# A change to a kernel

A Trainium2 kernel in raw Bass. Each change is traced through the code before it is run; then its result is given, and at the end why.

## The inputs

From the reference program:

~~~python
D_MODEL = 1024
BATCH = 1
SEQ = 128
DEPTH = 2
DEC_BATCH = 1
DEC_SEQ = 512
PAST_LEN = 128
GRID_W = 64
N_EVEN = (DEPTH + 1) // 2
N_ODD = DEPTH // 2
EPS = 1e-6
MIX_W = D_MODEL
FNET_W = MIX_W // 2
FNET_GROUPS = 4
FNET_GW = FNET_W // FNET_GROUPS
CONV_W = MIX_W // 2
CONV_HEADS = 8
SHORT_CONV_K = 3
EVEN_IN = FNET_W + 3 * CONV_W
SSM_INNER = 2 * D_MODEL
SSM_HEADDIM = 64
SSM_HEADS = SSM_INNER // SSM_HEADDIM
SSM_GROUPS = 8
SSM_STATE = 128
SSM_CONV_K = 3
SSM_CHUNK = 128
SSM_CONV_DIM = SSM_INNER + 2 * SSM_GROUPS * SSM_STATE
SSM_IN = SSM_INNER + SSM_CONV_DIM + 2 * SSM_HEADS
PEER_HEADS = 8
PEER_NKEYS = 128
PEER_EXPERTS = PEER_NKEYS * PEER_NKEYS
PEER_TOPK = 16
PEER_DKEY = 256
PEER_BLOCK = 128
kernel_name = "hybrid_fnet_shortconv_ssd_peer_diffusion_step"
~~~

The reference program's inputs, by name, type and shape:

~~~text
x_prompt: float32 [1, 128, 1024]
x_sample: float32 [1, 512, 1024]
c: float32 [1, 1024]
state_ssd_fwd: float32 [1, 1, 32, 64, 128]
state_ssd_bwd: float32 [1, 1, 32, 64, 128]
c_ctx: float32 [1024]
adaln_w: float32 [2, 1024, 6144]
adaln_b: float32 [2, 6144]
norm_mix: float32 [2, 1024]
norm_ffn: float32 [2, 1024]
norm_final: float32 [1024]
even_w_in: float32 [1, 1024, 2048]
even_conv_w: float32 [1, 3, 512]
even_w_out: float32 [1, 1024, 1024]
ssd_w_in: float32 [1, 1024, 6208]
ssd_conv_w: float32 [1, 3, 4096]
ssd_conv_b: float32 [1, 4096]
ssd_dt_bias: float32 [1, 2, 32]
ssd_a_log: float32 [1, 2, 32]
ssd_d: float32 [1, 32]
ssd_norm_w: float32 [1, 2048]
ssd_w_out: float32 [1, 2048, 1024]
peer_w_q: float32 [2, 1024, 2048]
peer_keys: float32 [2, 8, 2, 128, 128]
peer_u: float32 [2, 16384, 1024]
peer_v: float32 [2, 16384, 1024]
~~~

## The kernel

This version passes the check below. Parts that the changes do not touch are left out, as marked.

~~~python
import concourse.bass as bass
from concourse import mybir
from contextlib import ExitStack, contextmanager
F32 = mybir.dt.float32
F32R = mybir.dt.float32r
U32 = mybir.dt.uint32
ALU = mybir.AluOpType
ACT = mybir.ActivationFunctionType
AX = mybir.AxisListType
P = 128
D_MODEL = 1024
NCH = D_MODEL // P
SAMPLE, PROMPT = 512, 128
TOK = SAMPLE + PROMPT
TILES = TOK // P
HALF_TOK = TOK // 2
HALVES = (slice(0, HALF_TOK), slice(HALF_TOK, TOK))
# ... lines 18 to 21 left out
DEPTH = 2
GRID_W = 64
EPS = 1e-6
MODS = 6
# ... lines 26 to 38 left out
DENSE = 448
SPARSE = TOK - DENSE
HALF = P // 2
SPARSE_AT = (SAMPLE, SAMPLE - P)
SPARSE_TILES = len(SPARSE_AT)
# ... lines 44 to 51 left out
SLOTS = 8
HALF_RING = SLOTS // 2
NEG = -3.0e38
SH1, SC1, G1, SH2, SC2, G2 = range(MODS)
N_ADALN = MODS * NCH
N_FIRST = 2 * NCH
N_EVEN_IN = EVEN_IN // P
N_EVEN_OUT = NCH
N_WQ = 2048 // P
# ... lines 61 to 73 left out
COL_AT, NCOLS = {}, 0
# ... lines 75 to 83 left out
LE, LT, GE, GT, ONES, IDENT = range(6)
class Steps:
    def __init__(self, sem):
        self.sem, self.base, self.k = sem, 0, 0
    def did(self, ins):
        self.k += 1
        return ins.then_inc(self.sem, 1)
    def settle(self, eng):
        eng.wait_ge(self.sem, self.base + self.k)
# ... lines 93 to 100 left out
def bcast(ap, axis, n):
    v = ap.unsqueeze(axis)
    shape = list(v.shape)
    shape[axis] = n
    return v.broadcast_to(shape)
class Units:
    def __init__(self, by_token, ids, sgate, half_ids, half_gate, acc, raw, weight):
        self.by_token, self.all_ids, self.all_gates = by_token, ids, sgate
        self.half_ids, self.half_gate, self.accs = half_ids, half_gate, [acc, None]
        self.raw, self.weight = raw, weight
# ... lines 111 to 124 left out
def unit_jobs():
    dots, adds, stages = 0, 0, []
# ... lines 127 to 130 left out
        stages.append([job for pair in zip(d[:both], a[:both]) for job in pair] + d[both:] + a[both:])
        dots, adds = dots + n_dots, adds + n_adds
    return stages
def hybrid_trunk(nc, stream, keys, wdt, xin, cols_d, rows_d, masks_d, dft_d, state_in, cond_rows, ada_rows, u0, u1, v0, v1, norm_w_rows, y_out, state_out,
                 gates_dram, hidden_dram, x_park):
    ctx = ExitStack()
    with ctx:
        def sb(name, shape, dt=F32, into=ctx):
            return into.enter_context(nc.sbuf_tensor(name, shape, dt))
        def pb(name, cols=512, into=ctx):
            return into.enter_context(nc.psum_tensor(name, [P, cols], F32))
        def sem(name, into=ctx):
            return ctx.enter_context(nc.semaphore(name))
        xT = sb("xT", [P, NCH, TOK])
        ring = sb("ring", [P, SLOTS, 1024])
        cols = sb("cols", [P, NCOLS])
        rows = sb("rows", [P, NROWS])
        masks = sb("masks", [P, 6, P])
        mods_of = [sb(f"mods{layer}", [P, N_ADALN, 2]) for layer in range(DEPTH)]
        scale_mix = [sb(f"scale_mix{layer}", [P, NCH, 2]) for layer in range(DEPTH)]
        scale_ffn = [sb(f"scale_ffn{layer}", [P, NCH, 2]) for layer in range(DEPTH)]
        eps = sb("eps", [P, 1])
        def col(name, a=0, b=None):
            at, n = COL_AT[name]
            return cols[:, at + a:at + (n if b is None else b)]
# ... lines 156 to 158 left out
        half_loaded = [sem(f"half_loaded{k}") for k in range(2)]
        blocks_used = sem("blocks_used")
        consts_loaded = sem("consts_loaded")
        x_loaded = sem("x_loaded")
        dve_steps = Steps(sem("dve_steps"))
        act_steps = Steps(sem("act_steps"))
        pool_steps = Steps(sem("pool_steps"))
        at = [0]
        def take(n):
            first = at[0]
            at[0] += n
            return first
        def load_half(sp, k, block):
            sp.dma_start(ring[:, k * HALF_RING:(k + 1) * HALF_RING, :],
                         stream[bass.ds(block, HALF_RING)].rearrange("b p n -> p b n")).then_inc(half_loaded[k], 16)
        def feed(sp, first, n):
            last = min(first + n + SLOTS, N_BLOCKS) - SLOTS
            if last == first:
                return
            with sp.Fori(0, (last - first) // SLOTS) as i:
                for k in range(2):
                    sp.wait_ge(blocks_used, i * SLOTS + (first + (k + 1) * HALF_RING))
                    load_half(sp, k, i * SLOTS + (first + SLOTS + k * HALF_RING))
        def loaded(pe, s, round_):
            if s % HALF_RING == 0:
                pe.wait_ge(half_loaded[s // HALF_RING], round_ * 16 + 16)
        N_BLOCKS = stream.shape[0]
        def pair_matmul(out_s, out_p, lhsT, rhs, c, start, stop):
            nc.tensor.matmul(out_s, lhsT=lhsT, rhs=rhs[:, c, 0:SAMPLE], start=start, stop=stop)
            return nc.tensor.matmul(out_p, lhsT=lhsT, rhs=rhs[:, c, SAMPLE:TOK], start=start, stop=stop)
        norm_sems = [sem("norm_" + n) for n in ("squared", "summed", "rooted", "scaled", "modulated", "flipped")]
# ... lines 190 to 214 stand in the diff
                            nc.scalar.activation(sq[:, c % 2, :], xT[:, c, :], ACT.Square).then_inc(squared, 1)
                        act.wait_ge(summed, before + NCH)
                        nc.scalar.activation(rms[:, 0:SAMPLE], sum_s[:, :], ACT.Sqrt, bias=eps[:, :],
                                             scale=1.0 / D_MODEL).then_inc(rooted, 1)
                        nc.scalar.activation(rms[:, SAMPLE:TOK], sum_p[:, 0:PROMPT], ACT.Sqrt, bias=eps[:, :],
                                             scale=1.0 / D_MODEL).then_inc(rooted, 1)
# ... lines 221 to 246 stand in the diff
                            pe.wait_ge(squared, before + c + 1)
                            nc.tensor.matmul(sum_s[:, :], lhsT=masks[:, ONES, :], rhs=sq[:, c % 2, 0:SAMPLE],
# ... lines 249 to 280 stand in the diff
        def adaln_scale(layer, comp):
            dst, w = ((scale_mix, "norm_mix") if comp == SC1 else (scale_ffn, "norm_ffn"))
# ... lines 283 to 324 stand in the diff
                    last = nc.tensor.matmul(out, lhsT=w, rhs=rhs[:, c, part, cols_],
                                            start=start and n == 0, stop=stop and n == 2)
            return last
        PAIRS_IN = 2
# ... lines 329 to 343 stand in the diff
                    crow = sb(f"crow{tag}", [P, 2, D_MODEL], into=ph)
                    rows_in = sb(f"ada_in{tag}", [P, PAIRS_IN, 2, D_MODEL], into=ph)
                    junk = sb(f"ada_junk{tag}", [P, 2, D_MODEL], into=ph)
                    cond_in, cond_silu, ada_dotted, ada_biased, *pair_in = side_sems
                    uses, rows_before = side_done
                    side_done[:] = uses + 1, rows_before + n_side
                    dots_before, rounds_before = 2 * rows_before, rows_before // (2 * PAIRS_IN)
                    per = n_side // n_blocks
                    begin_row = lo - N_FIRST if layer == 0 else N_ADALN - N_FIRST + lo
# ... lines 353 to 360 stand in the diff
                                sp.wait_ge(ada_dotted, dots_before + 4 * (p - PAIRS_IN + 1))
                            sp.dma_start(rows_in[:, p % PAIRS_IN, :, :],
                                         ada_rows[begin_row + 2 * p:begin_row + 2 * p + 2].rearrange("b p n -> p b n"))\
                              .then_inc(pair_in[p % PAIRS_IN], 16)
                        sp.dma_start(crow[:, :, :], cond_rows).then_inc(cond_in, 16)
                        pairs = n_side // 2
                        ahead = min(PAIRS_IN, pairs)
                        for p in range(ahead):
                            load_pair(p)
                        for s in range(n_blocks):
                            while ahead < pairs and 2 * (ahead - PAIRS_IN + 1) <= per * (s + 1):
                                load_pair(ahead)
                                ahead += 1
# ... lines 374 to 398 stand in the diff
                                nc.gpsimd.tensor_tensor(wide[:, s % 2, 1, :], ring[:, s, :], wide[:, s % 2, 0, :].bitcast(F32),
# ... lines 400 to 405 stand in the diff
                                for s in range(o * each, (o + 1) * each):
                                    pe.wait_ge(blocks_used, i * SLOTS + (first + s + 1))
                                    for c in range(NCH):
                                        cc = (s - o * each) * NCH + c
                                        last = split_matmuls([b[:, 0:w] for b, w in zip(ps[o % 2], widths)],
                                                             wide[:, s % 2, 0, c * P:(c + 1) * P],
                                                             wide[:, s % 2, 1, c * P:(c + 1) * P], moving, cc,
                                                             cc == 0, cc == chunks - 1)
                                    last.then_inc(wide_used, 1)
# ... lines 415 to 420 stand in the diff
                                for e in range(o * per, (o + 1) * per):
                                    p, at_ = e // 2, rows_in[:, e // 2 % PAIRS_IN, e % 2, :]
                                    dve.wait_ge(pair_in[p % PAIRS_IN], (rounds_before + p // PAIRS_IN + 1) * 16)
                                    if e >= 2:
# ... lines 425 to 429 left out
                                dve.wait_ge(wide_used, o + 3)
                                evacuate(o, ps[o % 2]).then_inc(pair_free, 1)
                            dve.wait_ge(ada_dotted, dots_before + 2 * n_side)
                            to, bias = adaln_bias(layer, lo, hi)
                            nc.vector.tensor_tensor(to, to, bias, ALU.add).then_inc(ada_biased, 1)
                            dve.wait_ge(ada_biased, uses + 1)
# ... lines 436 to 439 left out
                        with dve.Fori(0, n_blocks // SLOTS) as i:
                            for o in range(per_round):
                                dve.wait_ge(wide_used, i * SLOTS + ((o + 1) * each + 2))
                                evacuate(i * per_round + o, ps[o % 2]).then_inc(pair_free, 1)
        def copy_halves(dst, halves=HALVES):
            def f(m, ps):
                for part, bank in zip(halves, ps):
                    last = nc.vector.tensor_copy(dst[:, bass.ds(m, 1), part].rearrange("p a t -> p (a t)"),
                                                 bank[:, 0:part.stop - part.start])
                return last
            return f
# ... lines 451 to 460 left out
        def split_into(dst, src, n):
            his = sem(f"his_{src.name}")
            with nc.Block() as block:
                @block.scalar
                def _(act):
                    for c in range(n):
                        nc.scalar.activation(dst[:, c, 0, :], src[:, c, :], ACT.Copy).then_inc(his, 1)
                @block.vector
                def _(dve):
                    for c in range(n):
                        dve.wait_ge(his, c + 1)
                        nc.vector.tensor_tensor(dst[:, c, 1, :], src[:, c, :], dst[:, c, 0, :].bitcast(F32), ALU.subtract)
        with nc.Block() as block:
            @block.sync
            def _(sp):
                sp.dma_start(cols[:, :], cols_d).then_inc(consts_loaded, 16)
                sp.dma_start(rows[:, :], rows_d).then_inc(consts_loaded, 16)
                sp.dma_start(masks[:, :, :], masks_d).then_inc(consts_loaded, 16)
# ... lines 479 to 485 stand in the diff
        def even_mixer():
            with ExitStack() as ph:
# ... lines 488 to 496 stand in the diff
                cos_t = dft[:, 0:2048].rearrange("p (t u) -> p t u", u=SAMPLE)
                sin_t = dft[:, 2048:4096].rearrange("p (t u) -> p t u", u=SAMPLE)
                both_c = dft[:, 4096:4096 + 256]
                cos_p, sin_p = dft[:, 4352:4480], dft[:, 4480:4608]
                by_c = sb("by_c", [P, TILES, GROUPS, 2 * P], into=between)
                PADDED = 8 * (GRID_W + 2) + PROMPT + 2
# ... lines 503 to 508 left out
                chan_done, chan_used, pos_done, pos_free = (sem(n) for n in ("chan_done", "chan_used", "pos_done", "pos_free"))
                with nc.Block() as block:
                    @block.sync
                    def _(sp):
                        sp.dma_start(dft[:, :], dft_d).then_inc(dft_loaded, 16)
# ... lines 514 to 574 left out
                project_split("even_out", N_EVEN_OUT, [(y2, part) for part in HALVES], add_gated_halves(G1, 0),
                              side=(1, 0, N_FIRST))
# ... lines 577 to 601 left out
        slot_landed = [sem(f"slot_landed{j}") for j in range(max(LENT_SLOTS + LATE_SLOTS, V_SLOTS))]
# ... lines 603 to 611 left out
        def peer(layer):
# ... lines 613 to 616 left out
                    def _(sp):
                        for s in peer_sems.values():
                            sp.sem_clear(s)
            with ExitStack() as sparse_life:
                by_token = sb(f"by_token{tag}", [P, SPARSE_TILES, D_MODEL], into=sparse_life)
# ... lines 622 to 627 left out
                units = Units(by_token, ids, sgate, half_ids, half_gate, acc, raw, weight)
                with ExitStack() as h_life:
                    h2 = sb(f"h2{tag}", [P, NCH, 2, DENSE], F32R, into=h_life)
                    idT = sb(f"idT{tag}", [P, 3, DENSE], into=h_life)
                    with ExitStack() as ph:
                        qT = sb(f"qT{tag}", [P, N_WQ, TOK], into=ph)
# ... lines 634 to 643 stand in the diff
                values(layer, tag, units)
        def top_keys(layer, tag, ph, h2, qT, keysT, idT, units):
            first = take(EARLY)
            H2 = 2 * PEER_HEADS
# ... lines 648 to 661 left out
            wide = sb(f"wide_early{tag}", [P, 2, 2, 1024], F32R, into=ph)
            gelu = sb(f"gelu_early{tag}", [P, 2, DENSE], into=ph)
            ps = [pb(f"pk{tag}{j}", into=ph) for j in range(3)]
# ... lines 665 to 895 left out
            def __init__(self, layer, stage, slots):
                self.layer, self.jobs, self.slots = layer, STAGE_JOBS[stage], slots
                self.first = sum(len(STAGE_JOBS[n]) for n in range(stage))
                self.target = []
                for k in range(len(self.jobs)):
                    landed_count[k % len(slots)] += 1
                    self.target.append(16 * landed_count[k % len(slots)])
# ... lines 903 to 973 left out
                    def _(pool):
                        for k in range(len(rows_in.jobs)):
                            rows_in.fetch(pool, units, k, jobs_done)
# ... lines 977 to 1105 left out
                    def _(pool):
                        for k in range(len(rows_in.jobs)):
                            rows_in.fetch(pool, units, k, jobs_done)
# ... lines 1109 to 1206 left out
                squares = sb("squares", [P, TILES, 4], into=ph)
# ... lines 1208 to 1239 left out
                        def _(sp):
                            sp.dma_start(wdt_s[:, 0:NCH, :], wdt).then_inc(wdt_loaded, 16)
# ... lines 1242 to 1258 left out
                        def _(act):
                            nc.scalar.activation(negA[:, :], row("a_log"), ACT.Exp).then_inc(dt_act, 1)
                            act.wait_ge(dt_act, 2)
                            nc.scalar.activation(t2[:, :, :], t2[:, :, :], ACT.Exp).then_inc(dt_act, 1)
                            act.wait_ge(dt_act, 4)
                            nc.scalar.activation(t3[:, :, :], t1[:, :, :], ACT.Ln).then_inc(dt_act, 1)
                            act.wait_ge(dec_done, 1)
                            for at_ in (IN_F, OUT_F, IN_B, OUT_B, ALL_F, ALL_B):
                                nc.scalar.activation(decay[:, :, at_:at_ + HEADS], tiles_of(at_), ACT.Exp).then_inc(dec_exp, 1)
# ... lines 1268 to 1298 left out
        def scan_groups(Y, hT, first, dt, dA, decay, state_w):
# ... lines 1300 to 1305 left out
            with ExitStack() as ph:
# ... lines 1307 to 1320 left out
                SF = sb("SF", [P, SAMPLE_TILES, GW], into=ph)
                SB = sb("SB", [P, SAMPLE_TILES, GW], into=ph)
# ... lines 1323 to 1344 left out
                with nc.Block() as block:
                    @block.sync
                    def _(sp):
                        feed(sp, first, N_SSD)
# ... lines 1349 to 1500 left out
                    def _(dve):
# ... lines 1502 to 1518 left out
                        def body(n, j, last_group):
# ... lines 1520 to 1528 left out
                            def carry(k):
# ... lines 1530 to 1539 left out
                                src, dst = (SF[:, t, :], SF[:, t + 1, :]) if d == 0 else (SB[:, t, :], SB[:, t - 1, :])
# ... lines 1541 to 1604 left out
        def gate_by_z(Y, hT, squares):
            first = take(N_Z)
            with ExitStack() as ph:
                h2 = sb("h_z", [P, NCH, 2, TOK], F32R, into=ph)
                split_into(h2, hT, NCH)
                wide = sb("wide_z", [P, 2, 2, 1024], F32R, into=ph)
# ... lines 1611 to 1613 left out
                ps = [pb(f"pz{t}", into=ph) for t in range(TILES)]
                his_done, wide_used, z_done, z_out, gated, w_in = (
# ... lines 1616 to 1618 left out
                    def _(sp):
                        sp.dma_start(w_row[:, :], norm_w_rows).then_inc(w_in, 16)
                        feed(sp, first, N_Z)
# ... lines 1622 to 1672 left out
                    def _(pool):
                        with pool.Fori(0, N_Z // SLOTS) as r:
                            for s in range(SLOTS):
                                pool.wait_ge(his_done, r * SLOTS + (s + 1))
                                nc.gpsimd.tensor_tensor(wide[:, s % 2, 1, :], ring[:, s, :], wide[:, s % 2, 0, :].bitcast(F32),
                                                        ALU.subtract).then_inc(blocks_used, 1)
# ... lines 1679 to 1694 left out
        def norm_y(Y, squares, y2):
            with ExitStack() as ph:
                ss = sb("ss", [P, TILES], into=ph)
                roots = sb("roots", [P, TILES, P], into=ph)
                BANKS = 4
                ps = [pb(f"pyt{j}", into=ph) for j in range(BANKS)]
                summed, rooted, spread, turned, his_out, los_out = (
                    sem("y_" + n) for n in ("summed", "rooted", "spread", "turned", "his_out", "los_out"))
                quarter = lambda k, part: y2[:, 4 * (k % 4):4 * (k % 4) + 4, part, (k // 4) * P:(k // 4 + 1) * P]
                by_block = lambda k: ps[k % BANKS][:, :].rearrange("p (b t) -> p b t", b=4)
                with nc.Block() as block:
                    @block.vector
                    def _(dve):
                        v = nc.vector
                        v.tensor_reduce(ss[:, :], squares[:, :, :], AX.X, ALU.add).then_inc(summed, 1)
                        dve.wait_ge(rooted, 1)
                        dve_steps.did(v.reciprocal(ss[:, :], ss[:, :]))
                        dve_steps.settle(dve)
                        for t in range(TILES):
                            v.tensor_scalar(roots[:, t, :], masks[:, IDENT, :], ss[:, t:t + 1], None, ALU.mult).then_inc(spread, 1)
                        for k in range(4 * TILES):
                            dve.wait_ge(his_out, k + 1)
                            v.tensor_tensor(quarter(k, 1), by_block(k), quarter(k, 0).bitcast(F32), ALU.subtract).then_inc(los_out, 1)
                    @block.scalar
                    def _(act):
                        act.wait_ge(summed, 1)
                        nc.scalar.activation(ss[:, :], ss[:, :], ACT.Sqrt, bias=eps[:, :], scale=1.0 / SSM_INNER).then_inc(rooted, 1)
                        for k in range(4 * TILES):
                            act.wait_ge(turned, k + 1)
                            nc.scalar.activation(quarter(k, 0), by_block(k), ACT.Copy).then_inc(his_out, 1)
                    @block.tensor
                    def _(pe):
                        for k in range(4 * TILES):
# ... lines 1728 to 1731 left out
                            for q in range(4):
                                last = nc.tensor.matmul(ps[k % BANKS][:, q * P:(q + 1) * P],
                                                        lhsT=Y[:, t, (4 * b + q) * P:(4 * b + q + 1) * P],
                                                        rhs=roots[:, t, :], start=True, stop=True)
                            last.then_inc(turned, 1)
        def scale_of(t):
# ... lines 1738 to 1744 stand in the diff
                lambda layer=layer: peer(layer),
            ]
        for stage in stages:
            stage()
        yT_out = sb("yT_out", [P, NCH, TOK])
        norm_modulate("last", yT_out, lambda c, k: col("norm_final", c, c + 1), None)
        stored = sem("stored")
        with nc.Block() as block:
            @block.sync
            def _(sp):
                sp.dma_start(y_out, yT_out[:, :, :]).then_inc(stored, 16)
                sp.wait_ge(stored, 16)
def kernel(**inputs):
# ... lines 1758 to 1761 left out
    def chunks(v):
# ... lines 1763 to 1786 left out
    cond = np.stack([a["c"][0], a["c_ctx"]], axis=1).reshape(NCH, P, 2).transpose(1, 0, 2).reshape(P, 2 * NCH)
# ... lines 1788 to 1799 left out
    masks = np.stack([k <= l, k < l, k >= l, k > l, k >= 0 * l, k == l], axis=1).astype(f32)
# ... lines 1801 to 1820 left out
    x_park = nc.dram_tensor("x_park", (P, NCH, TOK), F32, kind="Internal").ap()
# ... lines 1822 to 1827 left out
~~~

## The check

Each version is built for the chip and then run in the instruction-level simulator with its race detector on. The run must end, and the outputs must be finite and agree with the reference within bounds. A version can fail by a data race, a semaphore race, a deadlock, NaN or inf, wrong values, a read of memory that it has not written, or a refusal by the build. The simulator fills memory that was never written with NaN and refuses most reads of bytes that still belong to an earlier tile. The race detector takes semaphore waits and drains, with what follows from them, as order. Queue order serves between TensorE's matmuls and transposes, except in the row-tile case below; on another engine it does not order a compute instruction's write after an earlier compute instruction's read, whatever the distance. It also counts as data races, when nothing orders them, two engines on one PSUM bank and 32-partition quadrant, reads included; two matmuls from different row tiles of one tiling mode into one bank and quadrant; and two Pool instructions in which different Q7 cores both read or both write the same 16 partitions, the cores being counted from each operand's start partition. A wait on an engine's compute instruction covers its earlier compute instructions. Most reads of SBUF or PSUM bytes last written under another tensor's name are refused, padding included.

## Change 1, to the kernel above

~~~diff
--- before.py
+++ after.py
@@ -190,25 +190,18 @@
         norms_done, flips_done = [0], [0]
         halves_turned, half_copied = sem("halves_turned"), sem("half_copied")
         x_parked, x_back = sem("x_parked"), sem("x_back")
-        def norm_modulate(tag, dst, scale, shift, split=None, by_token=None, after_load=False):
+        def norm_modulate(tag, dst, scale, shift):
             with ExitStack() as ph:
                 sq = sb(f"sq{tag}", [P, 2, TOK], into=ph)
                 rms = sb(f"rms{tag}", [P, TOK], into=ph)
-                whole = sb(f"whole{tag}", [P, NCH, TOK], into=ph) if split else dst
                 sum_s, sum_p = pb(f"sums{tag}", into=ph), pb(f"sump{tag}", into=ph)
-                squared, summed, rooted, scaled, modulated, flipped = norm_sems
+                squared, summed, rooted, scaled, modulated = norm_sems[0:5]
                 calls = norms_done[0]
                 norms_done[0] += 1
                 before, rooted_before = calls * NCH, calls * 2
-                if by_token is not None:
-                    flipped_before = flips_done[0]
-                    flips_done[0] += 2 * SPARSE_TILES
-                    flip = [[pb(f"flip{tag}{t}{h}", into=ph) for h in range(2)] for t in range(SPARSE_TILES)]
                 with nc.Block() as block:
                     @block.scalar
                     def _(act):
-                        if after_load:
-                            act.wait_ge(x_loaded, 16)
                         for c in range(NCH):
                             if c >= 2:
                                 act.wait_ge(summed, before + c - 1)
@@ -221,26 +214,9 @@
                         for c in range(NCH):
                             act.wait_ge(scaled, before + c + 1)
                             for k, part in ((0, slice(0, SAMPLE)), (1, slice(SAMPLE, TOK))):
-                                last = nc.scalar.activation(whole[:, c, part], whole[:, c, part], ACT.Identity,
+                                last = nc.scalar.activation(dst[:, c, part], dst[:, c, part], ACT.Identity,
                                                             scale=scale(c, k), bias=shift(c, k) if shift else 0.0)
                             last.then_inc(modulated, 1)
-                        if by_token is not None:
-                            for t in range(SPARSE_TILES):
-                                for h in range(2):
-                                    act.wait_ge(flipped, flipped_before + 2 * t + h + 1)
-                                    rows_ = slice(0, P) if t == 0 else slice(HALF, P)
-                                    last = nc.scalar.activation(by_token[rows_, t, h * 512:(h + 1) * 512], flip[t][h][rows_, :],
-                                                                ACT.Copy)
-                            last.then_inc(halves_turned, 1)
-                    if by_token is not None:
-                        @block.sync
-                        def _(sp):
-                            calls_ = flips_done[0] // (2 * SPARSE_TILES)
-                            sp.dma_start(x_park, xT[:, :, :]).then_inc(x_parked, 16)
-                            sp.wait_ge(halves_turned, calls_)
-                            sp.dma_start(by_token[0:HALF, 1, :], by_token[HALF:P, 1, :]).then_inc(half_copied, 16)
-                            sp.wait_ge(half_copied, 16 * calls_)
-                            sp.wait_ge(x_parked, 16 * calls_)
                     @block.tensor
                     def _(pe):
                         for c in range(NCH):
@@ -249,32 +225,118 @@
                                              start=c == 0, stop=c == NCH - 1)
                             nc.tensor.matmul(sum_p[:, 0:PROMPT], lhsT=masks[:, ONES, :], rhs=sq[:, c % 2, SAMPLE:TOK],
                                              start=c == 0, stop=c == NCH - 1).then_inc(summed, 1)
-                        if by_token is not None:
-                            for t in range(SPARSE_TILES):
-                                for c in range(NCH):
-                                    if t == 0:
-                                        pe.wait_ge(modulated, before + c + 1)
-                                    ins = nc.tensor.transpose(flip[t][c // 4][:, (c % 4) * P:(c % 4 + 1) * P],
-                                                              whole[:, c, SPARSE_AT[t]:SPARSE_AT[t] + P],
-                                                              masks[:, IDENT, :])
-                                    if c % 4 == 3:
-                                        ins.then_inc(flipped, 1)
                     @block.vector
                     def _(dve):
                         dve.wait_ge(rooted, rooted_before + 2)
                         dve_steps.did(nc.vector.reciprocal(rms[:, :], rms[:, :]))
                         dve_steps.settle(dve)
                         for c in range(NCH):
-                            nc.vector.tensor_tensor(whole[:, c, :], xT[:, c, :], rms[:, :], ALU.mult).then_inc(scaled, 1)
-                        if split:
-                            for c in range(NCH):
-                                dve.wait_ge(modulated, before + c + 1)
-                                for to, part in split:
-                                    dve_steps.did(nc.vector.tensor_copy(to[:, c, 0, :], whole[:, c, part]))
-                                dve_steps.settle(dve)
-                                for to, part in split:
-                                    nc.vector.tensor_tensor(to[:, c, 1, :], whole[:, c, part], to[:, c, 0, :].bitcast(F32),
-                                                            ALU.subtract)
+                            nc.vector.tensor_tensor(dst[:, c, :], xT[:, c, :], rms[:, :], ALU.mult).then_inc(scaled, 1)
+        front_sems = [sem("front_" + n) for n in ("hi_cast", "split")]
+        fronts_done = [0]
+        class NormFront:
+            ACT_CASTS = (0, 1, 2, 4, 5, 6)
+            def __init__(self, temps, h2, scale, shift, by_token=None):
+                self.temps, self.h2, self.scale, self.shift, self.by_token = temps, h2, scale, shift, by_token
+                self.sq, self.rms, self.whole = temps[:, 0:2, :], temps[:, 2, :], temps[:, NCH:2 * NCH, :]
+                calls, fronts = norms_done[0], fronts_done[0]
+                norms_done[0] += 1
+                fronts_done[0] += 1
+                self.before, self.rooted_before = calls * NCH, calls * 2
+                self.cast_before, self.split_before = fronts * len(self.ACT_CASTS), fronts * NCH
+                if by_token is not None:
+                    self.flipped_before = flips_done[0]
+                    flips_done[0] += 2 * SPARSE_TILES
+            def on_banks(self, sums, flips):
+                self.sum_s, self.sum_p, self.flip = sums[0], sums[1], flips
+            def squares(self, act):
+                squared, summed = norm_sems[0:2]
+                for c in range(NCH):
+                    if c >= 2:
+                        act.wait_ge(summed, self.before + c - 1)
+                    nc.scalar.activation(self.sq[:, c % 2, :], xT[:, c, :], ACT.Square).then_inc(squared, 1)
+            def sums(self, pe):
+                squared, summed = norm_sems[0:2]
+                for c in range(NCH):
+                    pe.wait_ge(squared, self.before + c + 1)
+                    nc.tensor.matmul(self.sum_s[:, :], lhsT=masks[:, ONES, :], rhs=self.sq[:, c % 2, 0:SAMPLE],
+                                     start=c == 0, stop=c == NCH - 1)
+                    nc.tensor.matmul(self.sum_p[:, 0:PROMPT], lhsT=masks[:, ONES, :], rhs=self.sq[:, c % 2, SAMPLE:TOK],
+                                     start=c == 0, stop=c == NCH - 1).then_inc(summed, 1)
+            def roots(self, act):
+                summed, rooted = norm_sems[1:3]
+                act.wait_ge(summed, self.before + NCH)
+                nc.scalar.activation(self.rms[:, 0:SAMPLE], self.sum_s[:, :], ACT.Sqrt, bias=eps[:, :],
+                                     scale=1.0 / D_MODEL).then_inc(rooted, 1)
+                nc.scalar.activation(self.rms[:, SAMPLE:TOK], self.sum_p[:, 0:PROMPT], ACT.Sqrt, bias=eps[:, :],
+                                     scale=1.0 / D_MODEL).then_inc(rooted, 1)
+            def modulate(self, act):
+                scaled, modulated, hi_cast = norm_sems[3], norm_sems[4], front_sems[0]
+                for c in range(NCH):
+                    act.wait_ge(scaled, self.before + c + 1)
+                    for k, part in ((0, slice(0, SAMPLE)), (1, slice(SAMPLE, TOK))):
+                        last = nc.scalar.activation(self.whole[:, c, part], self.whole[:, c, part], ACT.Identity,
+                                                    scale=self.scale(c, k), bias=self.shift(c, k))
+                    last.then_inc(modulated, 1)
+                    if c in self.ACT_CASTS:
+                        act.wait_ge(modulated, self.before + c + 1)
+                        for to, part in self.h2:
+                            last = nc.scalar.activation(to[:, c, 0, :], self.whole[:, c, part], ACT.Copy)
+                        last.then_inc(hi_cast, 1)
+            def keep_flips(self, act):
+                flipped = norm_sems[5]
+                for h in range(2):
+                    act.wait_ge(flipped, self.flipped_before + 2 * (h + 1))
+                    for t in range(SPARSE_TILES):
+                        rows_ = slice(0, P) if t == 0 else slice(HALF, P)
+                        last = nc.scalar.activation(self.by_token[rows_, t, h * 512:(h + 1) * 512], self.flip[t][h][rows_, :],
+                                                    ACT.Copy)
+                last.then_inc(halves_turned, 1)
+            def reciprocal(self, dve):
+                rooted = norm_sems[2]
+                dve.wait_ge(rooted, self.rooted_before + 2)
+                dve_steps.did(nc.vector.reciprocal(self.rms[:, :], self.rms[:, :]))
+                dve_steps.settle(dve)
+            def scale_chunk(self, c):
+                nc.vector.tensor_tensor(self.whole[:, c, :], xT[:, c, :], self.rms[:, :], ALU.mult).then_inc(norm_sems[3], 1)
+            def split_chunk(self, dve, c):
+                modulated, (hi_cast, split) = norm_sems[4], front_sems
+                if c in self.ACT_CASTS:
+                    dve.wait_ge(hi_cast, self.cast_before + self.ACT_CASTS.index(c) + 1)
+                else:
+                    dve.wait_ge(modulated, self.before + c + 1)
+                    for to, part in self.h2:
+                        dve_steps.did(nc.vector.tensor_copy(to[:, c, 0, :], self.whole[:, c, part]))
+                    dve_steps.settle(dve)
+                for to, part in self.h2:
+                    last = nc.vector.tensor_tensor(to[:, c, 1, :], self.whole[:, c, part], to[:, c, 0, :].bitcast(F32),
+                                                   ALU.subtract)
+                last.then_inc(split, 1)
+            def scale_and_split(self, dve, ahead):
+                for c in range(NCH + ahead):
+                    if c < NCH:
+                        self.scale_chunk(c)
+                    if c >= ahead:
+                        self.split_chunk(dve, c - ahead)
+            def flip_chunk(self, pe, c):
+                pe.wait_ge(norm_sems[4], self.before + c + 1)
+                for t in range(SPARSE_TILES):
+                    ins = nc.tensor.transpose(self.flip[t][c // 4][:, (c % 4) * P:(c % 4 + 1) * P],
+                                              self.whole[:, c, SPARSE_AT[t]:SPARSE_AT[t] + P], masks[:, IDENT, :])
+                    if c % 4 == 3 and t == 1:
+                        ins.then_inc(norm_sems[5], 2)
+            def chunk_split(self, pe, c):
+                pe.wait_ge(front_sems[1], self.split_before + c + 1)
+            def park(self, sp):
+                sp.dma_start(x_park, xT[:, :, :]).then_inc(x_parked, 16)
+            def copy_half(self, sp):
+                calls_ = self.flipped_before // (2 * SPARSE_TILES) + 1
+                sp.wait_ge(halves_turned, calls_)
+                sp.dma_start(self.by_token[0:HALF, 1, :], self.by_token[HALF:P, 1, :]).then_inc(half_copied, 16)
+            def parked(self, sp):
+                calls_ = self.flipped_before // (2 * SPARSE_TILES) + 1
+                sp.wait_ge(half_copied, 16 * calls_)
+                sp.wait_ge(x_parked, 16 * calls_)
         def adaln_bias(layer, lo, hi):
             mods = mods_of[layer]
             return mods[:, lo:hi, :], bcast(col("adaln_b", layer * N_ADALN + lo, layer * N_ADALN + hi), 2, 2)
@@ -283,42 +345,38 @@
             return nc.vector.scalar_tensor_tensor(
                 dst[layer][:, :, :], in0=mods_of[layer][:, comp * NCH:(comp + 1) * NCH, :], scalar=1.0,
                 in1=bcast(col(w, layer * NCH, (layer + 1) * NCH), 2, 2), op0=ALU.add, op1=ALU.mult)
-        def first_adaln():
-            first = take(N_FIRST)
-            with ExitStack() as ph:
-                COLS = 96
-                scond = sb("scond", [P, NCH, 2], into=ph)
-                ps = [pb(f"psada{k}", into=ph) for k in range(4)]
-                silu_done, summed, biased = (sem("ada_" + n) for n in ("silu_done", "summed", "biased"))
-                with nc.Block() as block:
-                    @block.sync
-                    def _(sp):
-                        feed(sp, first, N_FIRST)
-                    @block.scalar
-                    def _(act):
-                        nc.scalar.activation(scond[:, :, :], col("cond").rearrange("p (c k) -> p c k", k=2),
-                                             ACT.Silu).then_inc(silu_done, 1)
-                    @block.tensor
-                    def _(pe):
-                        pe.wait_ge(silu_done, 1)
-                        for s in range(N_FIRST):
-                            loaded(pe, s % SLOTS, first // SLOTS + s // SLOTS)
-                            for c in range(NCH):
-                                last = nc.tensor.matmul(
-                                    ps[s // HALF_RING][:, (s % HALF_RING) * P:(s % HALF_RING) * P + COLS]
-                                    .rearrange("p (r k) -> p r k", k=2),
-                                    lhsT=ring[:, s % SLOTS, c * P:(c + 1) * P], rhs=bcast(scond[:, c, :], 1, COLS // 2),
-                                    start=c == 0, stop=c == NCH - 1)
-                            last.then_inc(blocks_used, 1)
-                    @block.vector
-                    def _(dve):
-                        for k in range(4):
-                            dve.wait_ge(blocks_used, first + (k + 1) * HALF_RING)
-                            to, bias = adaln_bias(0, k * HALF_RING, (k + 1) * HALF_RING)
-                            nc.vector.tensor_tensor(to, ps[k][:, :].rearrange("p (b c) -> p b c", b=HALF_RING)[:, :, 0:2], bias,
-                                                    ALU.add).then_inc(biased, 1)
-                        dve.wait_ge(biased, 4)
-                        adaln_scale(0, SC1)
+        class FirstAdaln:
+            COLS = 96
+            def __init__(self, into):
+                self.first = take(N_FIRST)
+                self.scond = sb("scond", [P, NCH, 2], into=into)
+                self.ps = [pb(f"psada{k}", into=into) for k in range(4)]
+                self.silu_done, self.biased = sem("ada_silu_done"), sem("ada_biased")
+                self.scale_ready = sem("ada_scale_ready")
+            def silu(self, act):
+                act.wait_ge(consts_loaded, 16 * 3)
+                nc.scalar.activation(self.scond[:, :, :], col("cond").rearrange("p (c k) -> p c k", k=2),
+                                     ACT.Silu).then_inc(self.silu_done, 1)
+            def products(self, pe, blocks):
+                if blocks.start == 0:
+                    pe.wait_ge(self.silu_done, 1)
+                for s in blocks:
+                    loaded(pe, s % SLOTS, self.first // SLOTS + s // SLOTS)
+                    for c in range(NCH):
+                        last = nc.tensor.matmul(
+                            self.ps[s // HALF_RING][:, (s % HALF_RING) * P:(s % HALF_RING) * P + self.COLS]
+                            .rearrange("p (r k) -> p r k", k=2),
+                            lhsT=ring[:, s % SLOTS, c * P:(c + 1) * P], rhs=bcast(self.scond[:, c, :], 1, self.COLS // 2),
+                            start=c == 0, stop=c == NCH - 1)
+                    last.then_inc(blocks_used, 1)
+            def biases(self, dve):
+                for k in range(4):
+                    dve.wait_ge(blocks_used, self.first + (k + 1) * HALF_RING)
+                    to, bias = adaln_bias(0, k * HALF_RING, (k + 1) * HALF_RING)
+                    nc.vector.tensor_tensor(to, self.ps[k][:, :].rearrange("p (b c) -> p b c", b=HALF_RING)[:, :, 0:2], bias,
+                                            ALU.add).then_inc(self.biased, 1)
+                dve.wait_ge(self.biased, 4)
+                adaln_scale(0, SC1).then_inc(self.scale_ready, 1)
         def split_matmuls(outs, w_hi, w_lo, moving, c, start, stop):
             for n, (w, part) in enumerate(((w_hi, 0), (w_hi, 1), (w_lo, 0))):
                 for out, (rhs, cols_) in zip(outs, moving):
@@ -329,15 +387,21 @@
         side_sems = [sem("ada_" + n) for n in ("cond_in", "cond_silu", "dotted", "side_biased")] + \
                     [sem(f"ada_pair_in{j}") for j in range(PAIRS_IN)]
         side_done = [0, 0]
-        def project_split(tag, n_blocks, moving, evacuate, chunks=NCH, side=None):
-            first = take(n_blocks)
+        def project_split(tag, n_blocks, moving, evacuate, chunks=NCH, side=None, front=None, adaln=False):
             each = chunks // NCH
             per_round = SLOTS // each
             with ExitStack() as ph:
+                opening = FirstAdaln(ph) if adaln else None
+                first = take(n_blocks)
                 wide = sb(f"wide{tag}", [P, 2, 2, 1024], F32R, into=ph)
                 widths = [part.stop - part.start for _, part in moving]
                 ps = [[pb(f"ps{tag}{j}{h}", into=ph) for h in range(2)] for j in range(2)]
                 pair_free, wide_used, hi_done = (sem(f"{n}_{tag}") for n in ("pair_free", "wide_used", "hi_done"))
+                if front is not None:
+                    flips = None
+                    if front.by_token is not None:
+                        flips = [[pb(f"flip{tag}{t}{h}", into=ph) for h in range(2)] for t in range(SPARSE_TILES)]
+                    front.on_banks(ps[1], flips)
                 if side is not None:
                     layer, lo, hi = side
                     n_side = hi - lo
@@ -353,8 +417,15 @@
                 with nc.Block() as block:
                     @block.sync
                     def _(sp):
+                        if opening is not None:
+                            feed(sp, opening.first, N_FIRST)
+                        if front is not None and front.by_token is not None:
+                            front.park(sp)
                         if side is None:
                             feed(sp, first, n_blocks)
+                            if front is not None and front.by_token is not None:
+                                front.copy_half(sp)
+                                front.parked(sp)
                             return
                         def load_pair(p):
                             if p >= PAIRS_IN:
@@ -374,25 +445,45 @@
                             if s % HALF_RING == HALF_RING - 1 and first + SLOTS + s < N_BLOCKS:
                                 sp.wait_ge(blocks_used, first + s + 1)
                                 load_half(sp, s // HALF_RING % 2, first + SLOTS + s + 1 - HALF_RING)
+                        if front is not None and front.by_token is not None:
+                            front.copy_half(sp)
+                            front.parked(sp)
                     @block.scalar
                     def _(act):
                         act.sem_inc(wide_used, 2)
+                        if opening is not None:
+                            opening.silu(act)
+                            act.wait_ge(x_loaded, 16)
                         def hi(i, s):
                             loaded(act, s, i + first // SLOTS)
                             act.wait_ge(wide_used, i * SLOTS + (s + 1))
                             nc.scalar.activation(wide[:, s % 2, 0, :], ring[:, s, :], ACT.Copy).then_inc(hi_done, 1)
-                        if side is None:
+                        if side is None and front is None:
                             with act.Fori(0, n_blocks // SLOTS) as i:
                                 for s in range(SLOTS):
                                     hi(i, s)
                             return
+                        if front is not None:
+                            front.squares(act)
+                        if opening is not None:
+                            front.roots(act)
                         for n in range(n_blocks):
                             hi(n // SLOTS, n % SLOTS)
-                            if n == 1:
+                            if front is not None and n == 1:
+                                if opening is None:
+                                    front.roots(act)
+                                if opening is not None:
+                                    act.wait_ge(opening.scale_ready, 1)
+                                front.modulate(act)
+                                if front.by_token is not None:
+                                    front.keep_flips(act)
+                            if side is not None and n == 1:
                                 act.wait_ge(cond_in, 16 * (uses + 1))
                                 nc.scalar.activation(crow[:, :, :], crow[:, :, :], ACT.Silu).then_inc(cond_silu, 1)
                     @block.gpsimd
                     def _(pool):
+                        if opening is not None:
+                            pool.wait_ge(blocks_used, first)
                         with pool.Fori(0, n_blocks // SLOTS) as i:
                             for s in range(SLOTS):
                                 pool.wait_ge(hi_done, i * SLOTS + (s + 1))
@@ -400,6 +491,25 @@
                                                         ALU.subtract).then_inc(blocks_used, 1)
                     @block.tensor
                     def _(pe):
+                        if front is not None:
+                            if opening is not None:
+                                opening.products(pe, range(0, SLOTS))
+                            front.sums(pe)
+                            if opening is not None:
+                                opening.products(pe, range(SLOTS, N_FIRST))
+                            for n in range(n_blocks):
+                                pe.wait_ge(pair_free, n + 1)
+                                pe.wait_ge(blocks_used, first + n + 1)
+                                for c in range(NCH):
+                                    if n == 0:
+                                        if front.by_token is not None:
+                                            front.flip_chunk(pe, c)
+                                        front.chunk_split(pe, c)
+                                    last = split_matmuls([b[:, 0:w] for b, w in zip(ps[n % 2], widths)],
+                                                         wide[:, n % 2, 0, c * P:(c + 1) * P],
+                                                         wide[:, n % 2, 1, c * P:(c + 1) * P], moving, c, c == 0, c == NCH - 1)
+                                last.then_inc(wide_used, 1)
+                            return
                         with pe.Fori(0, n_blocks // SLOTS) as i:
                             for o in range(per_round):
                                 pe.wait_ge(pair_free, i * per_round + (o + 1))
@@ -415,6 +525,16 @@
                     @block.vector
                     def _(dve):
                         dve.sem_inc(pair_free, 2)
+                        if front is not None:
+                            front.reciprocal(dve)
+                            if opening is not None:
+                                for c in range(NCH):
+                                    front.scale_chunk(c)
+                                opening.biases(dve)
+                                for c in range(NCH):
+                                    front.split_chunk(dve, c)
+                            else:
+                                front.scale_and_split(dve, 2)
                         if side is not None:
                             dve.wait_ge(cond_silu, uses + 1)
                             for o in range(n_blocks):
@@ -479,7 +599,6 @@
                 for k in range(2):
                     load_half(sp, k, k * HALF_RING)
                 sp.dma_start(xT[:, :, :], xin).then_inc(x_loaded, 16)
-                sp.wait_ge(consts_loaded, 48)
             @block.vector
             def _(dve):
                 nc.vector.memset(eps[:, :], EPS)
@@ -488,9 +607,9 @@
                 pT = sb("pT", [P, N_EVEN_IN, TOK], into=ph)
                 with ExitStack() as h_life:
                     h2 = sb("h2_even", [P, NCH, 2, TOK], F32R, into=h_life)
-                    norm_modulate("m0", h2, scale_of(scale_mix[0]), shift_of(SH1, 0), split=[(h2, slice(0, TOK))], after_load=True)
+                    front = NormFront(pT, [(h2, slice(0, TOK))], scale_of(scale_mix[0]), shift_of(SH1, 0))
                     project_split("even_in", N_EVEN_IN, [(h2, part) for part in HALVES], copy_halves(pT),
-                                  side=(0, N_FIRST, N_ADALN))
+                                  side=(0, N_FIRST, N_ADALN), front=front, adaln=True)
                 between = ExitStack()
                 dft = sb("dft", [P, 2 * SAMPLE_TILES * SAMPLE + 4 * P], into=between)
                 dft_loaded = sem("dft_loaded")
@@ -634,10 +753,10 @@
                         ranges = (slice(0, DENSE), slice(DENSE, TOK))
                         with ExitStack() as s_life:
                             h2s = sb(f"h2s{tag}", [P, NCH, 2, SPARSE], F32R, into=s_life)
-                            norm_modulate(f"f{layer}", None, scale_of(scale_ffn[layer]), shift_of(SH2, layer),
-                                          split=list(zip((h2, h2s), ranges)), by_token=by_token)
+                            front = NormFront(qT, list(zip((h2, h2s), ranges)), scale_of(scale_ffn[layer]), shift_of(SH2, layer),
+                                              by_token)
                             project_split(f"q{layer}", N_WQ, [(h2, slice(0, DENSE)), (h2s, slice(0, SPARSE))],
-                                          copy_halves(qT, ranges), side=(1, N_FIRST, N_ADALN) if layer == 0 else None)
+                                          copy_halves(qT, ranges), side=(1, N_FIRST, N_ADALN) if layer == 0 else None, front=front)
                         keysT = sb(f"keysT{tag}", [P, 2 * PEER_HEADS * KEYS], into=ph)
                         top_keys(layer, tag, ph, h2, qT, keysT, idT, units)
                     scatter_gates(layer, tag, h2, idT, units)
@@ -1738,7 +1857,7 @@
             return lambda c, k: t[:, c, k:k + 1]
         def shift_of(comp, layer):
             return lambda c, k: mods_of[layer][:, comp * NCH + c, k:k + 1]
-        stages = [first_adaln]
+        stages = []
         for layer in range(DEPTH):
             stages += [
                 ssd_mixer if layer % 2 else even_mixer,
~~~

### Trace

1. The hunks, in order.
   - `norm_modulate` loses split, flip, park and `after_load`, and keeps five semaphores.
   - `NormFront` is new. It uses `temps` chunks 0-2 and 8-15, six norm semaphores, `front_hi_cast`, `front_split` and the park and half-copy DMAs.
   - `first_adaln` becomes `FirstAdaln`: banks `psada0..3`, `scond`, `ada_scale_ready`.
   - `project_split` gains `front` and `adaln`, with new orders on SP, ACT, Pool, PE and DVE.
   - The opening block drops `sp.wait_ge(consts_loaded, 48)`.
   - `even_mixer` and `peer` pass `pT` and `qT` as `temps`. `stages` starts empty.

2. Space. `N_EVEN_IN` = 2048/128 = 16 and `N_WQ` = 16, so `temps[:, NCH:2 * NCH, :]` is chunks 8..15 and fits. The old `sq`, `rms` and `whole` go; the even projection gains only `scond`, 64 bytes a partition. PSUM: `even_in` holds 4 `psada` banks + 4 `ps` banks = 8. The query projection holds 4 `ps` + 4 `flip` = 8. The PSUM page gives 8 banks, so both fill it exactly, and the printed lines show no bank held for longer.

3. Constants: who waits now? ACT runs `act.wait_ge(consts_loaded, 16 * 3)`, the full count of three DMAs, then Silu. PE's first use of `masks[:, ONES, :]` is in `sums`, after `pe.wait_ge(self.silu_done, 1)` in the first `products`. DVE reads `adaln_b` in `biases`, after `rooted`, which ACT raised later than the constants wait. ACT itself waits `x_loaded` 16 before `squares`, and DVE's `xT` reads follow `rooted`. `eps` was written in the earlier block. Each removed wait has a replacement.

4. The ring and `blocks_used` in the opening. `FirstAdaln` takes blocks 0..15 before `first = take(n_blocks)`, so `first` = 16. `feed(sp, 0, 16)` waits for 4, 8, 12, 16 and loads blocks 8..23. PE's products 0..7 give 8; after `sums`, products 8..15 give 16. ACT's `hi(0, 0)` waits for round 0 + 16//8 = 2, value 48 on `half_loaded0`, which holds once block 16 has landed.
   Could Pool's increments meet a wait meant for PE's? Block 16 can be loaded with `blocks_used` at 12, so ACT can raise `hi_done` early. The line `pool.wait_ge(blocks_used, first)` holds Pool until 16, so DVE's waits 4, 8, 12, 16 and the feed's waits count PE alone. Afterwards Pool alone increments; PE waits 17 for n = 0 and 32 for n = 15.

5. Deadlock in the opening? ACT: silu, squares, roots, hi 0, hi 1, `scale_ready`, modulate. PE: products 0..7, sums, products 8..15, projection. Squares c = 2 waits `summed` 1, which PE gives after products that need only silu and the loads already issued. DVE: reciprocal, eight scalings, biases, then `adaln_scale(...).then_inc(self.scale_ready, 1)`, then splits. None of DVE's earlier waits needs modulate. `hi(0)` and `hi(1)` need `wide_used` 1 and 2, given by `act.sem_inc(wide_used, 2)`. No cycle. `scale_ready` also covers the shift, since DVE waited for `biased` 4 before it.

6. The query front. ACT does squares, hi 0, hi 1, roots, modulate, keep_flips. DVE's `scale_and_split(dve, 2)` issues scale 0, 1, 2 and then split 0, and ends with splits 6 and 7; each scaling precedes the split that depends on its modulation. For c = 0 PE waits `modulated` +1, transposes twice, waits `split` +1 and multiplies. For c = 7, PE passes split 6, transposes and raises `flipped` before asking for split 7. ACT waits for flips only after all its casts, so DVE can reach split 7. `hi(2)` then needs `wide_used` 3, which PE gives after n = 0. Layer 0's condition Silu follows `keep_flips`, while DVE asks for it only after its splits: no loop.

7. Counts over calls. `hi_cast` gets six per front (0, 1, 2, 4, 5, 6); c = 4 waits `cast_before` + 4. Chunks 3 and 7 are cast on DVE behind `modulated`, with `settle` before the subtraction. `split` gets eight. `flipped` gets `then_inc(norm_sems[5], 2)` at c = 3 and c = 7, so four, matching `2 * SPARSE_TILES`; ACT waits +2 then +4, each covering both tiles. Is an increment of 2 allowed? The Trainium skill's overview page says compute semaphores increment by 1, while the code already executes `sem_inc(wide_used, 2)`; an attached 2 is a different form, and no printed line shows it refused. This remains a small build risk.

8. PSUM sharing. The sums use `ps[1]`, which PE next writes at n = 1. ACT's root reads raise `rooted`; DVE scales and splits afterwards, and PE waited all eight splits in n = 0. So the reads precede the write. `keep_flips` h = 0 reads banks `flip[t][0]` while PE writes `flip[t][1]`: other banks. `biases` k reads `psada{k}` after its four blocks, and PE goes on to later banks. Within each bank the groups finish in turn, so the first-matmul flag clears no open sum.

9. Scratch overwritten by results. Evacuation 0 writes chunk 0, formerly `sq`, after `wide_used` 3, hence after PE's sums. Evacuation 2 writes `rms`: DVE's own earlier reads need more than queue order, and the chain DVE `split` → PE wait → `wide_used` → DVE wait supplies it. Evacuations 8..15 write `whole`. ACT's casts reach DVE through `hi_cast`, its in-place writes through `modulated`, and PE's transposes precede the matmul raising `wide_used`. In the layer-1 `Fori` the same first wait is 3. All reads are of bytes written under `pT` or `qT`.

10. Half copy and park. `calls_` is 1, then 2, from `flipped_before // 4 + 1`. `halves_turned` rises after both ACT copies of h = 1; the DMA fills `by_token[0:HALF, 1, :]`, and SP waits for its 16 and for `x_parked` before the block ends. `xT` is only read in this block.

11. Operands. The ACT `Copy` into F32R matches the form used for `wide`, and DVE reads it back bitcast after `hi_cast`. The subtraction's SBUF inputs all start at partition 0. Results equal the old arithmetic: cast, remainder, three products.

12. Weighing. The riskiest new access is the evacuation into `pT`/`qT` over live scratch; it is closed by `dve.wait_ge(wide_used, ...)` behind PE's `chunk_split` waits. The early Pool increment is closed by `pool.wait_ge(blocks_used, first)`. No fault was found; the increment of 2 and the exact eight banks leave some doubt. The forecast is a pass.

Verdict before the run: it passes the check (chance of passing: 84 in 100).

### Result

The version passed the check. It also gave the right result on a Trainium2 chip.

## Why change 1 passed

A near version failed with a semaphore race:

~~~text
SemaphoreRace: Pool (I-253) increments semaphore 102:blocks_used from 16 to 17 and is not ordered after SP (I-26261)'s wait for it >= 16, which can be met by PE (I-418) (incremented it to 13), PE (I-426) (incremented it to 14), PE (I-434) (incremented it to 15), PE (I-442) (incremented it to 16) and also by PE (I-418) (incremented it to 13), PE (I-426) (incremented it to 14), PE (I-434) (incremented it to 15) and this update: on hardware the wait may pass after either.
~~~

From that version to this one:

~~~diff
--- before.py
+++ after.py
@@ -483,4 +483,6 @@
                     @block.gpsimd
                     def _(pool):
+                        if opening is not None:
+                            pool.wait_ge(blocks_used, first)
                         with pool.Fori(0, n_blocks // SLOTS) as i:
                             for s in range(SLOTS):
~~~

`blocks_used` changes hands from PE to Pool within one block, and this is where the change could most easily break. `feed(sp, opening.first, N_FIRST)` waits for 4, 8, 12 and 16, and those counts must mean PE's products. Block 16 is requested at 12, and `opening.products(pe, range(SLOTS, N_FIRST))` is issued after `front.sums(pe)`. So ACT's `hi` can raise `hi_done` while PE still works on blocks 12 to 15.

In the near version Pool's first subtraction can then increment early. The message shows this: SP's wait for 16 can be met by PE's sixteenth increment, or by PE's fifteenth plus Pool's. The passing version adds `pool.wait_ge(blocks_used, first)` with `first` = 16, so every Pool increment follows all of PE's.

The rule comes from the message: a wait must not be satisfiable by alternative, unordered increments. By the code, an early pass would let SP reload slots 4 to 7 while PE still reads block 15, and would let DVE's wait for 16 in `biases` open before `psada3` is complete. That damage is not run. The later scratch reuse is ordered by `split`, then `wide_used`.

The trace in hindsight. The forecast was right. Step 4 decided it: it asked whether Pool's increments could meet a wait meant for PE, found block 16 loadable at 12, and closed the question with `pool.wait_ge(blocks_used, first)`. The near version's message confirms that suspicion. Its recounted numbers hold: feed waits 4, 8, 12, 16, `half_loaded0` at 48, PE waits 17 and 32. The pass settles step 7's doubt over `then_inc(norm_sems[5], 2)` and step 2's doubt over eight full PSUM banks; the correct result on the chip covers both there too. Step 2's remark that no earlier bank is still held rested on the printed lines only.

To carry over. When a merged phase lets a second engine increment a counter that another engine's waits still read, check whether its first increment can arrive before the first engine's last one. Look for a wait on the full first count ahead of it.
